# A change to a kernel

A Trainium2 kernel in Tile. Each change is traced through the code before it is run; then its result is given, and at the end why.

## The inputs

From the reference program:

~~~python
D_MODEL = 1024
BATCH = 1
SEQ = 256
DEPTH = 2
CTX_LEN = 256
GRID_W = 64
EPS = 1e-6
MLSTM_HEADS = 4
MLSTM_HEAD_DIM = D_MODEL // 8
MLSTM_WIDTH = MLSTM_HEADS * MLSTM_HEAD_DIM
MLSTM_CHUNK = 128
FORGET_BIAS = 4.0
SGU_GROUPS = 4
SGU_WIDTH = D_MODEL // 4
SGU_CHUNK = 128
CONV_WIDTH = D_MODEL // 4
CONV_K = 31
MIX_WIDTH = MLSTM_WIDTH + SGU_WIDTH + CONV_WIDTH
FFN_HIDDEN = int(math.ceil(8 * D_MODEL / 3 / 256)) * 256
Q_OFF = 0
K_OFF = MLSTM_WIDTH
V_OFF = 2 * MLSTM_WIDTH
O_OFF = 3 * MLSTM_WIDTH
GATE_OFF = 4 * MLSTM_WIDTH
SGU_OFF = GATE_OFF + 4 * MLSTM_HEADS
CONV_OFF = SGU_OFF + 2 * SGU_WIDTH
IN_COLS = CONV_OFF + 2 * CONV_WIDTH
HEAD_DIM = 64
N_HEADS = D_MODEL // HEAD_DIM
HEADS_A = N_HEADS // 2
HEADS_B = N_HEADS - HEADS_A
GQA_GROUP = 4
KV_A = HEADS_A // GQA_GROUP
KV_B = HEADS_B // GQA_GROUP
WINDOW = 128
Q_BLOCK = 128
HEADS_C = D_MODEL // (2 * HEAD_DIM)
FFN_HIDDEN_2 = ((8 * D_MODEL // 3 + 255) // 256) * 256
ROPE_THETA = 10000.0
NEG_INF = -1e30
def setup_inputs(seed=0):
    out = dict(first_inputs(seed))
    for name, value in second_inputs(seed + 1).items():
        if name != "x":
            out[name + "_2"] = value
    return out
def setup_inputs(seed=0):
    import zlib
    import numpy as np
    out = dict(_drawn_inputs(seed))
    spreads = {}
    factors = {'norm1_g': 5.265,
     'mlstm_g': 8.0,
     'sgu_ln_g': 8.0,
     'sgu_ln_b': 8.0,
     'sgu_b': 8.0,
     'conv_b': 8.0,
     'conv_ln_g': 8.0,
     'conv_ln_b': 8.0,
     'norm2_g': 6.511,
     'final_g': 2.76,
     'norm_mix_w_2': 8.0,
     'norm_ffn_w_2': 6.717,
     'ev_qn_a_2': 8.0,
     'ev_kn_a_2': 8.0,
     'ev_qn_b_2': 8.0,
     'ev_kn_b_2': 8.0,
     'ev_sink_a_2': 8.0,
     'od_qn_2': 8.0,
     'od_kn_2': 8.0,
     'od_lq1_2': 64.0,
     'od_lk1_2': 64.0,
     'od_lq2_2': 4.819,
     'od_lk2_2': 53.261,
     'od_subln_2': 64.0}
    for name, (base, spread) in spreads.items():
        noise = np.random.default_rng([zlib.crc32(name.encode()), seed]).standard_normal(out[name].shape)
        drawn = base * np.exp(spread * noise) if base else spread * noise
        out[name] = __import__('jax').numpy.asarray(drawn.astype(out[name].dtype))
    for name, factor in factors.items():
        out[name] = (out[name] * factor).astype(out[name].dtype)
    return out
~~~

## The kernel

This version passes the check below. Parts that the changes do not touch are left out, as marked.

~~~python
import math
from contextlib import ExitStack
import numpy as np
import concourse.bass as bass
import concourse.tile as tile
from concourse import mybir
F32 = mybir.dt.float32
F32R = mybir.dt.float32r
I32 = mybir.dt.int32
AF = mybir.ActivationFunctionType
ALU = mybir.AluOpType
AX = mybir.AxisListType
PSUM = bass.MemoryType.PSUM
D = 1024
KT = 8
T = 512
EPS = 1e-6
HID = 2816
HT = 22
HALF = 11
NEG = -1e30
CTX = (0, 256)
LAT = (256, 512)
ALL = (0, 512)
PV = {}
_off = 0
for _n, _w in (("bq", 4), ("bk", 4), ("bo", 4), ("bu", 2), ("ba", 2), ("bg", 2), ("bi", 1), ("bf", 1),
               ("mg", 4), ("cw", 62), ("cb", 2), ("clg", 2), ("clb", 2)):
    PV[_n] = (_off, _w)
    _off += _w
NPV = _off
RV = {"bv": (0, 512), "bs": (512, 256), "slg": (768, 256), "slb": (1024, 256)}
NRV = 1280
# ... lines 34 to 36 left out
CS = {"ident": (0, 128), "mf": (128, 128), "mb": (256, 128)}
NCS = 384
CG = {"sel": (0, 512), "reset": (512, 512)}
NCG = 1024
GN = {(0, 0, 1): 0, (0, 1, 1): 1, (0, 0, 2): 2, (0, 1, 2): 3, "final": 4,
# ... lines 42 to 44 left out
LOW = -300
SMM = 0
TAIL = 2
HEAD = 2
PTACT = True
MANUAL = False
LATE = 4
RATE = {"ev": 0.6, "evo": 1.5, "od": 1.8}
PE_C = [1, 3, 4]
PACE = {"m1": 1.5, "o": 1.0, "f00": 4.5, "d00": 3.0, "f01": 1.0, "d01": 1.0, "f10": 1.0, "d10": 1.0}
EV = ["k", "v", "qa0", "qa1", "qb0", "qb1"]
OD = ["k0", "q0", "k1", "q1", "k2", "q2", "k3", "q3", "v0", "v1", "v2", "v3"]
class Net:
    def __init__(self, ctx, tc, i, o, dbg=None):
        self.tc, self.nc, self.i, self.o, self.dbg = tc, tc.nc, i, o, dbg or {}
        nc = self.nc
        self.glob = ctx.enter_context(tc.tile_pool(name="glob", bufs=1))
        self.wp = ctx.enter_context(tc.tile_pool(name="wp", bufs=3))
        self.mp = ctx.enter_context(tc.tile_pool(name="mp", bufs=2))
        self.np_ = ctx.enter_context(tc.tile_pool(name="np", bufs=2))
        self.ps = ctx.enter_context(tc.tile_pool(name="ps", bufs=3, space=PSUM))
# ... lines 66 to 69 left out
        self.late = []
        self.bg, self.credit, self.fence = [], 0.0, None
        self.cols = g.tile([128, 4 * KT], F32, name="cols")
        nc.sync.dma_start(out=self.cols, in_=i["ccol"])
        nc.scalar.activation(out=self.cols, in_=self.cols, func=AF.Silu)
        self.cst = g.tile([128, NCS], F32, name="cst")
        nc.sync.dma_start(out=self.cst, in_=i["cst"])
        self.ident = self.C("ident")
        self.gn = g.tile([128, 9, KT], F32, name="gn")
        nc.sync.dma_start(out=self.gn, in_=i["gn"])
        self.mb_t = g.tile([128, 4, 48], F32, name="modb")
        nc.sync.dma_start(out=self.mb_t, in_=i["modb"])
        self.xT = [g.tile([128, T], F32, name=f"xT{k}") for k in range(KT)]
        self.ones = g.tile([128, 128], F32, name="ones")
        nc.vector.memset(self.ones, 1.0)
        self.aH = [g.tile([128, T], F32R, name=f"aH{k}") for k in range(KT)]
        self.aL = [g.tile([128, T], F32R, name=f"aL{k}") for k in range(KT)]
    def C(self, name):
        o, w = CS[name]
        return self.cst[:, o:o + w]
    def cvecs(self, b):
        nc = self.nc
        out = []
        for s in range(2):
            t = self.mp.tile([128, D], F32, tag="cv", name=f"cv{b}{s}")
            nc.sync.dma_start(out=t, in_=self.i["cvec"][2 * b + s:2 * b + s + 1, :].to_broadcast([128, D]))
            nc.scalar.activation(out=t, in_=t, func=AF.Silu)
            out.append(t)
        self.cv = out
    def mod_new(self, b, l):
        self.mod[b, l] = self.glob.tile([128, 2, 48], F32, name=f"mod{b}{l}")
        for w in (1, 2):
            self.modA[b, l, w] = self.glob.tile([128, 2, KT], F32, name=f"modA{b}{l}{w}")
    def mod_gain(self, b, l, c, s):
        wh = 1 if c == 1 else 2
        self.nc.vector.scalar_tensor_tensor(out=self.modA[b, l, wh][:, s, :], in0=self.mvec(b, l, c, s), scalar=1.0,
                                            in1=self.gn[:, GN[b, l, wh], :], op0=ALU.add, op1=ALU.mult)
    def mod_tile(self, b, l, j, streams):
        nc = self.nc
        m = self.mod[b, l]
        w = self.mp.tile([128, D], F32, tag="mw", bufs=2, name=f"mw{b}{l}{j}")
        nc.sync.dma_start(out=w, in_=self.i["modw"][b, l, j])
        for s in streams:
            junk = self.mp.tile([128, D], mybir.dt.bfloat16, tag="junk", bufs=1, name="junk")
            nc.vector.tensor_tensor_reduce(out=junk, in0=w, in1=self.cv[s], scale=1.0, scalar=0.0, op0=ALU.mult, op1=ALU.add,
                                           accum_out=m[:, s, j:j + 1])
        if j % 8 == 7:
            c = j // 8
            for s in streams:
                mv = self.mvec(b, l, c, s)
                nc.vector.tensor_tensor(out=mv, in0=mv, in1=self.mb_t[:, 2 * b + l, 8 * c:8 * c + 8], op=ALU.add)
                if c in (1, 4):
                    self.mod_gain(b, l, c, s)
    def mod_pe(self, c, room=None, between=None):
        nc = self.nc
        pm = self.mm_tile("pm")
        for k in range(KT):
            w = room.tile([128, D], F32, tag="mn", name=f"mn{c}{k}") if room else \
                self.mp.tile([128, D], F32, tag="mw", bufs=2, name=f"mn{c}{k}")
            nc.sync.dma_start(out=w, in_=self.i["modn"][PE_C.index(c), k])
            for h in range(2):
                nc.tensor.matmul(out=pm[32 * h:32 * h + 2, :], lhsT=self.cols[:, 2 * k:2 * k + 2], rhs=w[:, 512 * h:512 * h + 512],
                                 start=k == 0, stop=k == KT - 1)
            if between is not None:
                between(k)
        row = self.mp.tile([128, D], mybir.dt.bfloat16, tag="junk", bufs=1, name="row").bitcast(F32)[0:34, :]
        nc.vector.memset(row, 0.0)
        for h in range(2):
            nc.scalar.copy(out=row[32 * h:32 * h + 2, :], in_=pm[32 * h:32 * h + 2, :])
        p = self.mm_tile("pmt")
        for j in range(4):
            nc.tensor.transpose(out=p[:, 34 * j:34 * j + 34], in_=row[:, 128 * j:128 * j + 128], identity=self.ident[0:34, 0:34])
        pv = p[:, 0:136].rearrange("p (j m) -> p j m", j=4)
        for s in range(2):
            for h in range(2):
                j0 = 8 * c + 4 * h
                nc.vector.tensor_tensor(out=self.mod[0, 0][:, s, j0:j0 + 4], in0=pv[:, :, 32 * h + s], in1=self.mb_t[:, 0, j0:j0 + 4], op=ALU.add)
            if c in (1, 4):
                self.mod_gain(0, 0, c, s)
    def mod_first(self):
        for k in range(KT):
            self.nc.sync.dma_start(out=self.xT[k], in_=self.i["xT"][:, k, :])
        with self.tc.tile_pool(name="mf", bufs=4) as mf:
            self.mod_pe(1, mf, lambda k: self.mod_tile(0, 0, k, (0, 1)))
    def mod_queue(self, b, l, tiles, streams):
        for j in tiles:
            self.bg.append((len(streams), lambda j=j: self.mod_tile(b, l, j, streams)))
    def work(self, n):
        self.credit = min(self.credit + n, 2.0 * n + 2.0)
        while self.bg and self.credit >= self.bg[0][0]:
            c, fn = self.bg.pop(0)
            self.credit -= c
            if self.fence is None or c == 0:
                fn()
            else:
                with self.tc.issue_after(self.fence):
                    fn()
    def flush(self):
        while self.bg:
            self.work(2.0)
    def mvec(self, b, l, c, s):
        return self.mod[b, l][:, s, 8 * c:8 * c + 8]
    def rsq(self, x, n, scale):
        nc = self.nc
        t_ = lambda nm: self.np_.tile([128, 8], F32, tag=nm, name=nm)[:, :n]
        a, u, y = t_("nw_a"), t_("nw_u"), t_("nw_y")
        ts, tt, stt = nc.vector.tensor_scalar, nc.vector.tensor_tensor, nc.vector.scalar_tensor_tensor
        ts(out=a, in0=x, scalar1=scale, scalar2=EPS, op0=ALU.mult, op1=ALU.add)
        ts(out=u.bitcast(I32), in0=a.bitcast(I32), scalar1=1, scalar2=None, op0=ALU.logical_shift_right)
        ts(out=y.bitcast(I32), in0=u.bitcast(I32), scalar1=-1, scalar2=0x5F3759DF, op0=ALU.mult, op1=ALU.add)
        for _ in range(3):
            tt(out=u, in0=y, in1=y, op=ALU.mult)
            stt(out=u, in0=u, scalar=-0.5, in1=a, op0=ALU.mult, op1=ALU.mult)
            stt(out=y, in0=u, scalar=1.5, in1=y, op0=ALU.add, op1=ALU.mult)
        return y
    def rstd_rows(self, sqs, n, scale, pc, pb):
        nc = self.nc
        nt = n // 128
        for t in range(nt):
            for i, sq in enumerate(sqs):
                nc.tensor.matmul(out=pc[:, t:t + 1], lhsT=sq[:, 128 * t:128 * t + 128], rhs=self.ones[:, 0:1],
                                 start=i == 0, stop=i == len(sqs) - 1)
        y = self.rsq(pc[:, :nt], nt, scale)
        dg = self.np_.tile([128, T], F32, tag="dg", bufs=1, name="dg")
        for t in range(nt):
            nc.vector.tensor_scalar(out=dg[:, 128 * t:128 * t + 128], in0=self.ident, scalar1=y[:, t:t + 1], scalar2=None, op0=ALU.mult)
        nc.tensor.matmul(out=pb[:, :n], lhsT=self.ones, rhs=dg[:, :n], start=True, stop=True)
    def rstd(self, src, cols, pc, pb):
# ... lines 198 to 201 left out
        for k in range(KT):
            sq = self.np_.tile([128, 256], F32, tag="sq", bufs=3, name="sq")
            nc.scalar.activation(out=sq[:, :n], in_=src[k][:, c0:c1], func=AF.Square)
            if k == KT - 1:
                break
            if acc is None:
                acc = sq
            else:
                a2 = self.np_.tile([128, 256], F32, tag="sqa", name="sqa")
# ... lines 211 to 213 left out
    def norm(self, src, cols, A, B, room=None):
        nc = self.nc
        c0, c1 = cols
        n = c1 - c0
        with ExitStack() as ctx:
            if room is None:
                pp = ctx.enter_context(self.tc.tile_pool(name="nps", bufs=1, space=PSUM))
                room = lambda nm: pp.tile([128, T], F32, name=nm)
            pc, pb = room("npc"), room("npb")
            self.rstd(src, cols, pc, pb)
            for k in range(KT):
                t = self.np_.tile([128, 256], F32, tag="xn", name="xn")[:, :n]
                hi, lo = self.aH[k][:, c0:c1], self.aL[k][:, c0:c1]
                b = B[:, k:k + 1]
                nc.vector.scalar_tensor_tensor(out=t, in0=src[k][:, c0:c1], scalar=A[:, k:k + 1], in1=pb[:, :n],
                                               op0=ALU.mult, op1=ALU.mult)
                nc.scalar.activation(out=hi, in_=t, func=AF.Identity, bias=b, scale=1.0)
                last = nc.vector.scalar_tensor_tensor(out=lo, in0=t, scalar=b, in1=hi, op0=ALU.add, op1=ALU.subtract)
            self.fence = last.ins
    def split_plain(self, x, hi, lo):
        self.nc.scalar.copy(out=hi, in_=x)
        self.nc.vector.tensor_tensor(out=lo, in0=x, in1=hi, op=ALU.subtract)
    def weights(self, src, n=1024):
        nc = self.nc
        pool, tg = self.wsrc[self.wcount % len(self.wsrc)]
        self.wcount += 1
        kw = {} if not tg else {"bufs": 1}
        raw = pool.tile([128, 1024], F32, tag="raw" + tg, name="raw", **kw)
        nc.sync.dma_start(out=raw[:, :n], in_=src)
        hi = pool.tile([128, 1024], F32R, tag="hi" + tg, name="whi", **kw)
        nc.scalar.copy(out=hi[:, :n], in_=raw[:, :n])
        lo = pool.tile([128, 1024], F32R, tag="lo" + tg, name="wlo", **kw)
        nc.vector.tensor_tensor(out=lo[:, :n], in0=raw[:, :n], in1=hi[:, :n], op=ALU.subtract)
        return hi, lo
    def more_weights(self, pool, n):
        self.wsrc = [(self.wp, "")] * 3 + [(pool, f"x{j}") for j in range(n)]
        self.wcount = 0
    def less_weights(self):
        self.wsrc = [(self.wp, "")]
    def mm3(self, out, wh, wl, xh, xl, start, stop):
        mm = self.nc.tensor.matmul
        mm(out=out, lhsT=wh, rhs=xh, start=start, stop=False)
        mm(out=out, lhsT=wh, rhs=xl, start=False, stop=False)
        mm(out=out, lhsT=wl, rhs=xh, start=False, stop=stop)
    def accA(self, outs, ws, xs, cols, first=True, last=True):
        c0, c1 = cols
        H, L = xs
        n = len(H)
        for k in range(n):
            q = slice(128 * k, 128 * k + 128)
            for out, w in zip(outs, ws):
                self.mm3(out, w[0][:, q], w[1][:, q], H[k][:, c0:c1], L[k][:, c0:c1], first and k == 0, last and k == n - 1)
    def accB(self, out, ws, t):
        for k in range(KT):
            w, q = ws[k // 4], slice(256 * (k % 4), 256 * (k % 4) + 256)
            xh, xl = self.aH[k][:, 128 * t:128 * t + 128], self.aL[k][:, 128 * t:128 * t + 128]
            self.mm3(out, xh, xl, w[0][:, q], w[1][:, q], k == 0, k == KT - 1)
    def mm_tile(self, name="mm"):
        return self.ps.tile([128, T], F32, tag="mm", name=name)
    @staticmethod
    def order(n, colsets, head, tail):
        if len(colsets) == 1:
            return [(j, colsets[0]) for j in range(n)]
        out = [(j, c) for c in colsets for j in range(head)]
        out += [(j, ALL) for j in range(head, n - tail)]
        out += [(j, c) for c in colsets for j in range(n - tail, n)]
        return out
    def residual(self, j, ps, cols, gains):
        nc = self.nc
        c0, c1 = cols
        for s, (a, b) in ((1, CTX), (0, LAT)):
            a, b = max(a, c0), min(b, c1)
            if a < b:
                nc.vector.scalar_tensor_tensor(out=self.xT[j][:, a:b], in0=ps[:, a - c0:b - c0],
                                               scalar=gains[s][:, j:j + 1], in1=self.xT[j][:, a:b],
                                               op0=ALU.mult, op1=ALU.add)
    def out_proj(self, src, colsets, gains, pace, after=None):
        ws = {}
        for j, cols in self.order(KT, colsets, 0, TAIL):
            if j not in ws:
                ws[j] = self.weights(src[j])
            n = cols[1] - cols[0]
            p = self.mm_tile("po")
            self.accA([p[:, :n]], [ws[j]], (self.aH, self.aL), cols)
            self.residual(j, p, cols, gains)
            if after is not None and j == KT - 1 and cols == CTX:
                after()
            self.work(pace)
    def ffn(self, gu, dn, colsets, gains, phase, after=None):
        nc = self.nc
        pace, pace_d = PACE.get("f" + phase, 0), PACE.get("d" + phase, 0)
        both = len(colsets) == 2
        with self.tc.tile_pool(name="ffn", bufs=1) as fp:
            self.more_weights(fp, 2)
            w_h = T if both else 256
            off = 0 if both else 256
            hs = []
            for hf in range(2):
                tg = "" if both else str(hf) + "_"
                hH = [fp.tile([128, w_h], F32R, tag=f"hH{tg}{i}", name=f"hH{i}") for i in range(HALF)]
                hL = [fp.tile([128, w_h], F32R, tag=f"hL{tg}{i}", name=f"hL{i}") for i in range(HALF)]
                hs.append((hH, hL))
                ws = {}
                for i, cols in self.order(HALF, colsets, HEAD if hf == 0 else 0, 0):
                    if i not in ws:
                        ws[i] = [self.weights(gu[hf * HALF + i, e]) for e in range(2)]
                    c0, c1 = cols
                    n = c1 - c0
                    pg, pu = self.mm_tile("pg"), self.mm_tile("pu")
                    xs = (self.aH, self.aL)
                    if i == 0 and hf == 0:
                        self.accA([pg[:, :n], pu[:, :n]], ws[i], xs, cols)
                    else:
                        self.accA([pg[:, :n]], [ws[i][0]], xs, cols)
                        self.accA([pu[:, :n]], [ws[i][1]], xs, cols)
                    sg = fp.tile([128, T], F32, tag="sg", bufs=2, name="sg")
                    nc.scalar.activation(out=sg[:, :n], in_=pg[:, :n], func=AF.Silu)
                    h = fp.tile([128, T], F32, tag="hf", bufs=2, name="hf")
                    nc.vector.tensor_tensor(out=h[:, :n], in0=pu[:, :n], in1=sg[:, :n], op=ALU.mult)
                    self.split_plain(h[:, :n], hH[i][:, c0 - off:c1 - off], hL[i][:, c0 - off:c1 - off])
                    self.work(pace * n / w_h)
                if both:
                    self.down([dn[hf]], colsets, gains, [(hH, hL)], pace_d, hf == 1, after)
            if not both:
                self.down([dn[0], dn[1]], colsets, gains, hs, pace_d, False)
        self.less_weights()
    def down(self, dns, colsets, gains, hs, pace, skew, after=None):
        both = len(colsets) == 2
        ws = {}
        todo = [(q, a, b) for q in range(len(dns)) for a, b in ((0, 6), (6, HALF))]
        for j, cols in (self.order(KT, colsets, 0, TAIL if skew else 0) if both else [(j, LAT) for j in range(KT)]):
            c0, c1 = cols if both else (0, 256)
            p = self.mm_tile("pd")
            for n, (q, a, b) in enumerate(todo):
                if (j, n) not in ws:
                    ws[j, n] = self.weights(dns[q][j][:, 128 * a:128 * b], 128 * (b - a))
                H, L = hs[q]
                self.accA([p[:, :c1 - c0]], [ws[j, n]], (H[a:b], L[a:b]), (c0, c1), n == 0, n == len(todo) - 1)
            self.residual(j, p, cols, gains)
            if skew and after is not None and j == KT - 1 and cols == CTX:
                after()
            self.work(pace)
    def mixer1(self, l, pace):
        nc, tc = self.nc, self.tc
        last = l == 1
        with ExitStack() as ctx:
            mx = ctx.enter_context(tc.tile_pool(name="mx", bufs=1))
            pp = ctx.enter_context(tc.tile_pool(name="pp", bufs=1, space=PSUM))
            pv = mx.tile([128, NPV], F32, name="pv")
            nc.sync.dma_start(out=pv, in_=self.i["pv1"][l])
            sel = mx.tile([128, 512], F32, name="sel")
            nc.sync.dma_start(out=sel, in_=self.i["cstg"][:, 0:512])
            rv = mx.tile([128, NRV], F32, name="rv")
            nc.sync.dma_start(out=rv, in_=self.i["rv1"][l:l + 1, :].to_broadcast([128, NRV]))
            sgb = mx.tile([128, 2, 128], F32, name="sgb")
            nc.sync.dma_start(out=sgb, in_=self.i["sgub"][l])
            sws = mx.tile([128, 4, 128], F32, name="sws")
            nc.sync.dma_start(out=sws, in_=self.i["sguw"][l])
            def V(name, j=0):
                return pv[:, PV[name][0] + j:PV[name][0] + j + 1]
            def R(name):
                return rv[:, RV[name][0]:RV[name][0] + RV[name][1]]
            def temp(name):
                return mx.tile([128, T], F32, tag="tmp", bufs=2, name=name)
            qT = mx.tile([128, 4, T], F32, name="qT")
            kT = mx.tile([128, 4, T], F32, name="kT")
            va = mx.tile([128, 4, 4, 129], F32, name="va")
            nc.vector.memset(va[:, :, :, 128:129], 1.0)
            so = [mx.tile([128, T], F32, name=f"so{h}") for h in range(4)]
            uT = [mx.tile([128, T], F32, name=f"uT{h}") for h in range(2)]
            vs = mx.tile([128, 4, 256], F32, name="vs")
            cv = [mx.tile([128, T], F32, name=f"cv{h}") for h in range(2)]
            pc = [mx.tile([128, 286], F32, name=f"pc{h}") for h in range(2)]
            px0 = mx.tile([128, 4, 94], F32, name="px0")
            px1 = mx.tile([128, 640], F32, name="px1")
            if not last:
                for h in range(2):
                    nc.vector.memset(pc[h][:, 0:15], 0.0)
# ... lines 392 to 396 left out
            RT = mx.tile([128, T], F32, name="RT")
            MW = mx.tile([128, T], F32, name="MW")
            cols = mx.tile([128, 4, 100], F32, name="cols")
            en = mx.tile([128, 4, 36], F32, name="en")
            xc = LAT if last else ALL
            c0, c1 = xc
            n_x = c1 - c0
            toks = (2, 3) if last else (0, 1, 2, 3)
            def interior(j):
                lat = px0[:, :, 15:79] if j == 0 else px1[:, 192:448].rearrange("p (r w) -> p r w", r=4)
                return pc[j][:, 15:271], lat
            def rows4(ap):
                return ap.rearrange("p (r w) -> p r w", r=4)
# ... lines 410 to 461 left out
            with tc.tile_pool(name="gp", bufs=1) as gp:
                G = gp.tile([36, T], F32, name="G")
                FG = gp.tile([36, T], F32, name="FG")
                reset = gp.tile([36, T], F32, name="reset")
# ... lines 466 to 473 left out
                tmp = gp.tile([36, T], F32, name="g_t")
# ... lines 475 to 480 left out
                bc = gp.tile([36, T], F32, name="bc")
# ... lines 482 to 486 left out
                d0 = gp.tile([36, T], F32, name="d0")
# ... lines 488 to 491 left out
                M = MW[0:36, :]
# ... lines 493 to 498 left out
                mi = gp.tile([36, 4], F32, name="mi")
# ... lines 500 to 506 left out
                for c in range(4):
                    p = self.ps.tile([128, T], F32, tag="aux", bufs=1, name="ptr")
# ... lines 509 to 511 left out
            tp = ctx.enter_context(tc.tile_pool(name="tp", bufs=1))
            Cst = [tp.tile([128, 4, 129], F32, name=f"Cst{d_}") for d_ in range(2)]
            hs, sts = {}, {}
            def tokens(c):
                return slice(128 * c, 128 * c + 128)
            def big(name, bufs=2):
                return tp.tile([128, 4, 128], F32, tag=name, bufs=bufs, name=name)
            def step(c, d_, first, update, output):
# ... lines 520 to 522 left out
                def spread(r):
                    pb = pp.tile([128, 4, 128], F32, tag="bc", name="pb")
                    for h in range(4):
                        nc.tensor.matmul(out=pb[:, h, :], lhsT=sel[r:r + 4, 128 * h:128 * h + 128], rhs=MW[r:r + 4, tokens(c)],
                                         start=True, stop=True)
                    return pb
                pb = spread(row)
                E = big("E")
# ... lines 531 to 535 left out
                if not first:
# ... lines 537 to 539 left out
                    dec = tp.tile([128, 4], F32, tag="dec", bufs=2, name="dec")
                    nc.vector.tensor_copy(out=dec, in_=wb[:, :, tl])
                if update:
                    p = self.ps.tile([128, T], F32, tag="aux", bufs=1, name="pkn")
# ... lines 544 to 548 left out
                if output:
                    if c not in sts:
                        sts.clear()
                        st = pp.tile([128, 4, 128], F32, tag="st", name="st")
# ... lines 553 to 559 left out
                    nm = pp.tile([128, 4, 256], F32, tag="nu", name="nm")
# ... lines 561 to 564 left out
                    den = tp.tile([128, 4], F32, tag="den", bufs=2, name="den")
# ... lines 566 to 576 left out
                if update:
                    U = pp.tile([128, 4, 256], F32, tag="nu", name="U")
# ... lines 579 to 586 left out
            def post(c):
# ... lines 588 to 590 left out
                ss = tp.tile([128, 4], F32, tag="pss", bufs=2, name="pss")
# ... lines 592 to 594 left out
                p = self.ps.tile([128, T], F32, tag="aux", bufs=1, name="pht")
# ... lines 596 to 601 left out
            def taps(ct, out, src_, ks_):
                for n_, k_ in enumerate(ks_):
                    w = V("cw", ct * 31 + k_)
                    if n_ == 0:
                        nc.vector.tensor_scalar(out=out, in0=src_(k_), scalar1=w, scalar2=V("cb", ct), op0=ALU.mult, op1=ALU.add)
                    else:
                        stt(out=out, in0=src_(k_), scalar=w, in1=out, op0=ALU.mult, op1=ALU.add)
            def conv(ct):
                if not last:
                    taps(ct, cv[ct][:, 0:256], lambda k_: pc[ct][:, k_:k_ + 256], range(31))
                if ct == 0:
                    taps(0, rows4(cv[0][:, 256:512]), lambda k_: px0[:, :, k_:k_ + 64], range(31))
                else:
                    taps(1, cv[1][:, 256:512], lambda k_: px1[:, 64 * (k_ - 12):64 * (k_ - 12) + 256], range(12, 19))
            def conv_norm():
                p = self.ps.tile([128, T], F32, tag="aux", bufs=1, name="pcm")
# ... lines 618 to 625 left out
                pc_ = self.ps.tile([128, T], F32, tag="aux", bufs=1, name="pcv")
                pb_ = pp.tile([128, T], F32, tag="bc", name="pcb")
# ... lines 628 to 631 left out
            def sgu_norm():
# ... lines 633 to 635 left out
                mv = tp.tile([128, 4, 2], F32, name="mv")
                for t in toks:
                    st6 = tp.tile([128, 6], F32, tag="st6", bufs=2, name="st6")
# ... lines 639 to 647 left out
            def sgu_mix(ct):
                p = self.ps.tile([128, T], F32, tag="aux", bufs=1, name="psg")
# ... lines 650 to 673 left out
            def mods():
                if not last:
                    for c in PE_C[1:]:
                        with tc.high_priority(offset=LOW):
                            self.mod_pe(c)
# ... lines 679 to 683 left out
    def rows2(self, mx):
        rows = mx.tile([128, NR2], F32, name="rows")
        self.nc.sync.dma_start(out=rows, in_=self.i["rv2"].to_broadcast([128, NR2]))
        self.rot = mx.tile([128, 256], F32, name="rot")
        self.nc.sync.dma_start(out=self.rot, in_=self.i["rot"])
        return rows
    def tables(self, mx, rows, names, tag, scale=1.0):
        nc = self.nc
        n = len(names)
        C = mx.tile([128, 2, n, 64], F32, name=f"tC{tag}")
        S = mx.tile([128, 2, n, 64], F32, name=f"tS{tag}")
        W = mx.tile([128, n, 64], F32, name=f"tW{tag}")
# ... lines 696 to 705 left out
        if n == 1:
            C, S, W = C.to_broadcast([128, 2, 4, 64]), S.to_broadcast([128, 2, 4, 64]), W.to_broadcast([128, 4, 64])
        return C, S, W.unsqueeze(1).to_broadcast([128, 2, 4, 64])
    def ahead(self, srcs):
        nxt = None
        for src in srcs:
            w, nxt = nxt, self.weights(src)
            if w is not None:
                yield w
        yield nxt
# ... lines 716 to 730 left out
    def fill_late(self, n):
        fs, self.late = self.late[:n], self.late[n:]
        for f in fs:
            for _ in f():
                yield 0.43
    def stream(self, *parts):
        for part in parts:
            n, had = 0, len(self.late)
            for c in part:
                yield c
                n += 1
                if n == LATE and had:
                    yield from self.fill_late(had)
            if had and n < LATE:
                yield from self.fill_late(had)
    def weave(self, main, fill, rate):
        debt = 0.0
        for c in main:
            debt += c * rate
            while debt > 0.0:
                d = next(fill, None)
                if d is None:
                    break
                debt -= d
    def drain(self, fill):
        for _ in fill:
            pass
    @staticmethod
    def pipe(units):
        seq = []
        for u in list(units) + [None] * 4:
            seq.append(u)
            for st, lag in ((0, 0), (1, 2), (2, 3), (3, 4)):
                if len(seq) > lag and seq[-1 - lag] is not None:
                    f, cost = seq[-1 - lag][st]
                    if f is not None:
                        f()
                        yield cost
    def qk(self, mx, pp, p, tab, rotate, kind, dst):
        nc = self.nc
        C, S, W = tab
        sq = mx.tile([128, 8, 64], F32, tag="q_sq", bufs=1, name="q_sq")
        nc.scalar.activation(out=sq, in_=p.rearrange("p (g d) -> p g d", d=64), func=AF.Square)
        ss = mx.tile([128, 8], F32, tag="q_ss", bufs=2, name="q_ss")
        nc.vector.tensor_reduce(out=ss, in_=sq, axis=AX.X, op=ALU.add)
        y = self.rsq(ss, 8, 1.0 / 64.0)
        t1 = mx.tile([128, 8, 64], F32, tag="q_t1", bufs=2, name="q_t1")
# ... lines 778 to 787 left out
        if kind == "q":
            st = mx.tile([128, 8, 2, 64], F32R, tag="q_st", bufs=2, name="q_st")
            nc.scalar.copy(out=st[:, :, 0, :], in_=t1)
            nc.vector.tensor_tensor(out=st[:, :, 1, :], in0=t1, in1=st[:, :, 0, :], op=ALU.subtract)
            def late():
                for t in range(2):
                    self.turned(pp, [st[:, 4 * t + h, :, :] for h in range(4)], dst[:, :, 128 * t:128 * t + 128])
                    yield
            return late
        sts = []
        for t in range(2):
            st = mx.tile([128, 4, 4, 64], F32R, tag="q_st", bufs=2, name="k_st")
# ... lines 800 to 803 left out
        def late():
            for t in range(2):
                for e in range(2):
                    self.turned(pp, [sts[t][:, h, 2 * e:2 * e + 2, :] for h in range(4)], dst[e][:, :, 128 * t:128 * t + 128])
                    yield
        return late
    def turn_tile(self, pp, name):
        self.tcount = 1 - self.tcount
        if self.tcount:
            return pp.tile([128, 4, 128], F32, tag="pt", name=name)
        return self.ps.tile([128, T], F32, tag="aux", bufs=1, name=name).rearrange("p (h d) -> p h d", h=4)
    def turned(self, pp, srcs, dst):
        nc = self.nc
        pt = self.turn_tile(pp, "ptq")
        for h, a in enumerate(srcs):
            nc.tensor.transpose(out=pt[:, h, :], in_=a.bitcast(F32).rearrange("p e d -> p (e d)"), identity=self.ident)
        nc.scalar.copy(out=dst, in_=pt)
    def scores(self, pp, q, ks, n):
        self.scount += 1
        S = self.mm_tile("S") if SMM and self.scount % SMM == 0 else pp.tile([128, T], F32, tag="S", bufs=2, name="S")
        nc = self.nc
        nc.tensor.matmul(out=S[:, :n], lhsT=q, rhs=ks[0][:, :n], start=True, stop=False)
        nc.tensor.matmul(out=S[:, :n], lhsT=q, rhs=ks[1][:, :n], start=False, stop=True)
        return S
    def transposed(self, mx, pp, P, nk, on_act):
        nc = self.nc
        pt = self.turn_tile(pp, "ptp")
        for kc in range(nk):
            nc.tensor.transpose(out=pt[:, kc, :], in_=P[:, 128 * kc:128 * kc + 128], identity=self.ident)
        PT = mx.tile([128, 4, 128], F32, tag="P", bufs=5, name="PT")
        (nc.scalar.copy if on_act else nc.vector.tensor_copy)(out=PT[:, :nk, :], in_=pt[:, :nk, :])
        return PT
    def even(self):
        nc, tc = self.nc, self.tc
        with ExitStack() as ctx:
            mx = ctx.enter_context(tc.tile_pool(name="mx", bufs=1))
            pp = ctx.enter_context(tc.tile_pool(name="pp", bufs=1, space=PSUM))
# ... lines 841 to 845 left out
            nsink = mx.tile([128, 8], F32, name="nsink")
            nc.vector.tensor_scalar(out=nsink, in0=sink, scalar1=-1.0, scalar2=None, op0=ALU.mult)
            ks = [mx.tile([128, 4, T], F32R, name=f"ks{e}") for e in range(2)]
            vN = mx.tile([128, 4, 256], F32, name="vN")
            y32 = [mx.tile([128, T], F32, name=f"y32_{k}") for k in range(KT)]
# ... lines 851 to 854 left out
            def chunk(nme, toks):
                if nme[0] == "q" and nme not in qs:
                    qs[nme] = mx.tile([128, 4, T], F32R, tag="qs", bufs=2, name="qs")
                def done(pr, p):
                    sl = slice(256 * pr, 256 * pr + 256)
                    if nme == "v":
                        nc.scalar.copy(out=vN[:, 2 * pr:2 * pr + 2, :], in_=p.rearrange("p (t d) -> p t d", t=2))
                    elif nme == "k":
                        return self.qk(mx, pp, p, tabs["k"], pr == 1, "k", [k_[:, :, sl] for k_ in ks])
                    else:
                        return self.qk(mx, pp, p, tabs[nme[:2]], pr == 1, "q", qs[nme][:, :, sl])
                return self.chunk(ws, toks, done)
            mf, mb = self.C("mf"), self.C("mb")
            def units(g, t):
                nk = 2 if t < 2 else 4
                n = 128 * nk
                G = {}
                def unit(e):
                    h = 4 * g + e
                    U = {}
                    def first():
                        if e == 0:
                            G["sm"] = mx.tile([128, 4], F32, tag="sm", bufs=3, name="sm")
                            G["nm"] = mx.tile([128, 4], F32, tag="nmx", bufs=3, name="nmx")
                        S = self.scores(pp, qs[EV[2 + g]][:, e, 128 * t:128 * t + 128], [k_[:, g, :] for k_ in ks], n)
# ... lines 880 to 886 left out
                        U["P"] = mx.tile([128, T], F32, tag="P", bufs=5, name="P")
                        nc.scalar.activation(out=U["P"][:, :n], in_=S[:, :n], func=AF.Exp, bias=m1, scale=1.0,
                                             accum_out=G["sm"][:, e:e + 1])
                    def second():
                        U["PT"] = self.transposed(mx, pp, U["P"], nk, PTACT or e % 2)
                    def third():
                        if e == 0:
                            G["po"] = pp.tile([128, 4, 64], F32, tag="po", name="pov")
# ... lines 895 to 901 left out
                        if g < 2:
                            es = mx.tile([128, 4], F32, tag="es", bufs=2, name="es")
# ... lines 904 to 907 left out
                        G["oN"] = mx.tile([128, 4, 64], F32, tag="oN", bufs=2, name="oN")
                        nc.vector.tensor_tensor(out=G["oN"], in0=po, in1=sm.unsqueeze(2).to_broadcast([128, 4, 64]), op=ALU.mult)
                    def fourth():
                        pt = self.turn_tile(pp, "pto")
                        for a in range(2):
                            nc.tensor.transpose(out=pt[:, a, :], in_=G["oN"][:, 2 * a:2 * a + 2, :].rearrange("p h d -> p (h d)"),
                                                identity=self.ident)
                            nc.scalar.copy(out=y32[2 * g + a][:, 128 * t:128 * t + 128], in_=pt[:, a, :])
                    return (first, 0.11 * nk), (second, 0.06 * nk), (third, 0.21 * nk), (fourth if e == 3 else None, 0.15)
                return [unit(e) for e in range(4)]
            def split(cols):
                c0, c1 = cols
                for k in range(KT):
                    self.split_plain(y32[k][:, c0:c1], self.aH[k][:, c0:c1], self.aL[k][:, c0:c1])
            with ExitStack() as man:
# ... lines 923 to 935 left out
                self.layer_norm(1, 0, 2, CTX, lambda nm: pp.tile([128, T], F32, tag="S", bufs=2, name=nm))
                self.drain(self.out_stream(ws, range(KT), LAT, self.gains(1, 0, 1)))
    def out_stream(self, ws, js, cols, gains):
        n = cols[1] - cols[0]
        for j in js:
            p = self.mm_tile("po")
            w = next(ws)
            for k in range(KT):
                q = slice(128 * k, 128 * k + 128)
                self.mm3(p[:, :n], w[0][:, q], w[1][:, q], self.aH[k][:, cols[0]:cols[1]], self.aL[k][:, cols[0]:cols[1]], k == 0, k == KT - 1)
                if k % 2:
                    yield 0.64
            self.residual(j, p, cols, gains)
    def odd(self):
        nc, tc = self.nc, self.tc
        lam_init = 0.8 - 0.6 * math.exp(-0.3 * 1)
        with ExitStack() as ctx:
            mx = ctx.enter_context(tc.tile_pool(name="mx", bufs=1))
            pp = ctx.enter_context(tc.tile_pool(name="pp", bufs=1, space=PSUM))
            rows = self.rows2(mx)
            tabs = {"k": self.tables(mx, rows, ("ok",), "k"), "q": self.tables(mx, rows, ("oq",), "q", 0.125)}
            lam = mx.tile([128, 2], F32, name="lam")
            lj = mx.tile([128, 64], F32, name="lj")
# ... lines 959 to 963 left out
            nlam = mx.tile([128, 1], F32, name="nlam")
            nc.vector.tensor_tensor(out=nlam, in0=lam[:, 1:2], in1=lam[:, 0:1], op=ALU.subtract)
            nc.vector.tensor_scalar(out=nlam, in0=nlam, scalar1=-lam_init, scalar2=None, op0=ALU.add)
            sub = mx.tile([128, 128], F32, name="sub")
            o, w_ = R2["sub"]
            nc.vector.tensor_scalar(out=sub, in0=rows[:, o:o + w_], scalar1=1.0 - lam_init, scalar2=None, op0=ALU.mult)
            y32 = [mx.tile([128, 256], F32, name=f"y32_{k}") for k in range(KT)]
            lim = float(np.finfo(np.float32).max) / 4096.0
            K = {}
            ws = self.ahead([self.i["win3"][2 * OD.index(f"{n}{j}") + e] for j in range(4) for n in "kqv" for e in range(2)]
                            + [self.i["wout"][3][j] for j in range(KT)])
            def chunk(nme, j):
                sl = lambda pr: slice(256 * pr, 256 * pr + 256)
                if nme == "k":
                    ks = K["k", j] = [mx.tile([128, 4, T], F32R, tag=f"ks{e}", bufs=2 if e == 0 else 1, name=f"ks{e}") for e in range(2)]
                    return self.chunk(ws, (0, 1, 2, 3), lambda pr, p: self.qk(mx, pp, p, tabs["k"], pr == 1, "k", [k_[:, :, sl(pr)] for k_ in ks]))
                if nme == "q":
                    q = K["q", j] = mx.tile([128, 4, 256], F32R, tag="qs", bufs=1, name="qs")
                    return self.chunk(ws, (2, 3), lambda pr, p: self.qk(mx, pp, p, tabs["q"], True, "q", q))
                vN = K["v", j] = mx.tile([128, 4, 256], F32, tag="vN", bufs=2, name="vN")
                def done(pr, p):
                    nc.scalar.copy(out=vN[:, 2 * pr:2 * pr + 2, :], in_=p.rearrange("p (t d) -> p t d", t=2))
                return self.chunk(ws, (0, 1, 2, 3), done)
            def units(j, t):
                G = {}
                def unit(e):
                    U = {"P": []}
                    def first(a):
                        if a == 0:
                            U["sm"] = mx.tile([128, 2], F32, tag="sm", bufs=4, name="sm")
                            U["nm"] = mx.tile([128, 2], F32, tag="nmx", bufs=4, name="nmx")
                        S = self.scores(pp, K["q", j][:, 2 * e + a, 128 * t:128 * t + 128], [k_[:, 2 * e + a, :] for k_ in K["k", j]], T)
                        m1 = U["nm"][:, a:a + 1]
                        nc.vector.tensor_reduce(out=m1, in_=S, axis=AX.X, op=ALU.max, negate=True)
                        P = mx.tile([128, T], F32, tag="P", bufs=5, name="P")
                        nc.scalar.activation(out=P, in_=S, func=AF.Exp, bias=m1, scale=1.0, accum_out=U["sm"][:, a:a + 1])
                        U["P"].append(P)
                        if a == 0:
                            return
# ... lines 1003 to 1007 left out
                    def second():
                        U["PT"] = self.transposed(mx, pp, U["P"][0], 4, True)
                    def third():
                        if e == 0:
                            G["po"] = pp.tile([128, 2, 128], F32, tag="po", name="pov")
# ... lines 1013 to 1018 left out
                        ab = mx.tile([128, 2, 128], F32, tag="ab", bufs=1, name="ab")
# ... lines 1020 to 1022 left out
                        ss = mx.tile([128, 2], F32, tag="o_ss", bufs=2, name="o_ss")
                        nc.vector.tensor_reduce(out=ss, in_=ab, axis=AX.X, op=ALU.add)
                        ok = mx.tile([128, 2], F32, tag="o_ok", bufs=2, name="o_ok")
# ... lines 1026 to 1029 left out
                        oN = G["oN"] = mx.tile([128, 2, 128], F32, tag="oN", bufs=2, name="oN")
                        nc.vector.tensor_tensor(out=oN, in0=po, in1=ok.unsqueeze(2).to_broadcast([128, 2, 128]), op=ALU.mult)
                        nc.vector.tensor_tensor(out=oN, in0=oN, in1=sub.unsqueeze(1).to_broadcast([128, 2, 128]), op=ALU.mult)
                    def fourth():
                        pt = self.turn_tile(pp, "pto")
                        for a in range(2):
                            nc.tensor.transpose(out=pt[:, a, :], in_=G["oN"][:, a, :], identity=self.ident)
                            nc.scalar.copy(out=y32[2 * j + a][:, 128 * t:128 * t + 128], in_=pt[:, a, :])
                    no = (None, 0.0)
                    return [((lambda: first(0)), 0.43), no, no, no], [((lambda: first(1)), 0.43), (second, 0.21), (third, 0.86), (fourth if e else None, 0.15)]
                return [x for e in range(2) for x in unit(e)]
            with ExitStack() as man:
# ... lines 1042 to 1052 left out
                for k in range(KT):
                    self.split_plain(y32[k], self.aH[k][:, 256:512], self.aL[k][:, 256:512])
                self.drain(self.out_stream(ws, range(KT), LAT, self.gains(1, 1, 1)))
    def layer_norm(self, b, l, which, cols, room=None):
        sh = 0 if which == 1 else 3
        s = 1 if cols == CTX else 0
        self.norm(self.xT, cols, self.modA[b, l, which][:, s, :], self.mvec(b, l, sh, s), room)
    def gains(self, b, l, which):
        c = 2 if which == 1 else 5
        return [self.mvec(b, l, c, s) for s in range(2)]
    def dumpx(self, name):
        if name in self.dbg:
            for k in range(KT):
                self.nc.sync.dma_start(out=self.dbg[name][:, k, :], in_=self.xT[k])
    def dumpa(self, name):
        if name in self.dbg:
            for k in range(KT):
                for a in range(0, T, 256):
                    t = self.np_.tile([128, 256], F32, tag="xn", name="dbg")
                    self.nc.vector.tensor_tensor(out=t, in0=self.aH[k][:, a:a + 256], in1=self.aL[k][:, a:a + 256], op=ALU.add)
                    self.nc.sync.dma_start(out=self.dbg[name][:, k, a:a + 256], in_=t)
    def run(self, stop=None):
        nc, i = self.nc, self.i
        both = [CTX, LAT]
        for b in range(2):
            for l in range(2):
                self.mod_new(b, l)
        self.cvecs(0)
        self.mod_first()
        self.mod_queue(0, 0, range(16, 24), (0, 1))
        for c in both:
            self.layer_norm(0, 0, 1, c)
        self.mixer1(0, PACE["m1"])
        self.flush()
        self.mod_queue(0, 0, range(40, 48), (0, 1))
        self.mod_queue(0, 1, range(0, 16), (0, 1))
        self.mod_queue(0, 1, range(16, 48), (0,))
        self.bg.append((0, lambda: self.cvecs(1)))
        self.mod_queue(1, 0, range(48), (0, 1))
        self.mod_queue(1, 1, range(0, 16), (0, 1))
        self.mod_queue(1, 1, range(16, 48), (0,))
        self.out_proj(i["wout"][0], both, self.gains(0, 0, 1), PACE["o"], lambda: self.layer_norm(0, 0, 2, CTX))
        self.layer_norm(0, 0, 2, LAT)
        self.ffn(i["wgu"][0], i["wdn"][0], both, self.gains(0, 0, 2), "00", lambda: self.layer_norm(0, 1, 1, CTX))
        self.dumpx("x00")
        if stop == "x00":
            return
        self.layer_norm(0, 1, 1, LAT)
        self.dumpa("h01")
        self.mixer1(1, 0)
        self.dumpa("y01")
        for k in range(KT):
            nc.sync.dma_start(out=self.xT[k][:, 0:256], in_=i["ctx2T"][:, k, :])
        self.out_proj(i["wout"][1], [LAT], self.gains(0, 1, 1), 0)
        self.layer_norm(0, 1, 2, LAT)
        self.layer_norm(1, 0, 1, CTX)
        self.ffn(i["wgu"][1], i["wdn"][1], [LAT], self.gains(0, 1, 2), "01")
# ... lines 1110 to 1112 left out
        with self.tc.tile_pool(name="nps", bufs=1, space=PSUM) as pp:
            pc = pp.tile([128, T], F32, name="npc")
            pb = pp.tile([128, T], F32, name="npb")
            self.rstd(self.xT, LAT, pc, pb)
            for k in range(KT):
                nc.vector.scalar_tensor_tensor(out=self.xT[k][:, 256:512], in0=self.xT[k][:, 256:512],
                                               scalar=self.gn[:, GN["final"], k:k + 1], in1=pb[:, :256], op0=ALU.mult, op1=ALU.mult)
        self.dumpx("xf")
        self.layer_norm(1, 0, 1, LAT)
        self.dumpa("h10")
        self.even()
        self.dumpx("xa10")
        self.layer_norm(1, 0, 2, LAT)
        self.ffn(i["wgu"][2], i["wdn"][2], both, self.gains(1, 0, 2), "10", lambda: self.layer_norm(1, 1, 1, CTX))
        self.dumpx("x10")
        if stop == "x10":
            return
        self.flush()
        self.layer_norm(1, 1, 1, LAT)
        self.odd()
        self.layer_norm(1, 1, 2, LAT)
        self.ffn(i["wgu"][3], i["wdn"][3], [LAT], self.gains(1, 1, 2), "11")
        for k in range(KT):
            nc.sync.dma_start(out=self.o["out"][:, k, :], in_=self.xT[k][:, 256:512])
def lay(inp):
    f = lambda n: np.asarray(inp[n], dtype=None)
    out = {}
    tT = lambda a: a.T.reshape(KT, 128, -1).transpose(1, 0, 2)
    out["xT"] = np.concatenate([tT(f("ctx")[0]), tT(f("x")[0])], axis=2)
    out["ctx2T"] = tT(f("ctx_2")[0])
# ... lines 1143 to 1149 left out
    out["modb"] = mb.transpose(2, 0, 1)
    col = lambda v: v.reshape(-1, 128).T
    gn = [f("norm1_g")[0], f("norm1_g")[1], f("norm2_g")[0], f("norm2_g")[1], f("final_g"),
          f("norm_mix_w_2")[0], f("norm_mix_w_2")[1], f("norm_ffn_w_2")[0], f("norm_ffn_w_2")[1]]
# ... lines 1154 to 1171 left out
    cl = np.tile(np.arange(64, dtype=np.float32), rows)
# ... lines 1173 to 1177 left out
    out["rot"] = np.concatenate([cc, ss], axis=1)
    chunk = lambda w: w.reshape(KT, 128, -1).transpose(1, 0, 2)
    halves = lambda w: chunk(w).reshape(128, 2, 1024).transpose(1, 0, 2)
    Q, K, V, O, GT, SG, CV = 0, 512, 1024, 1536, 2048, 2064, 2576
    base = {"q": Q, "k": K, "o": O, "u": SG, "a": CV, "g": CV + 256}
    wins, pvs, rvs = [], [], []
    for l in range(2):
        w, b = f("w_in")[l], f("b_in")[l]
        zw, zb = np.zeros((D, 28), np.float32), np.zeros((28,), np.float32)
        gi = lambda n: w[:, GT + 4 * n:GT + 4 * n + 4]
        bi = lambda n: b[GT + 4 * n:GT + 4 * n + 4]
        gates = np.concatenate([gi(0), zw, gi(2), zw, gi(1), zw, gi(3), zw], axis=1)
        def tile_(t):
            if t == "gates":
                return gates
            o = base[t[0]] + 128 * int(t[1])
            return w[:, o:o + 128]
        arr = []
        for t in IN1:
# ... lines 1197 to 1199 left out
            else:
                arr.append(chunk(tile_(t)).reshape(128, 1024))
        wins.append(np.stack(arr))
        z92 = np.zeros((92,), np.float32)
# ... lines 1204 to 1237 left out
def build(tc, i, o, dbg=None, stop=None):
    with ExitStack() as ctx:
        Net(ctx, tc, i, o, dbg).run(stop)
def kernel(**inputs):
# ... lines 1242 to 1245 left out
    for name, a in lay(inputs).items():
        arrays["in_" + name] = a
        i[name] = nc.dram_tensor("in_" + name, a.shape, mybir.dt.from_np(a.dtype), kind="ExternalInput").ap()
    o = {"out": nc.dram_tensor("out_0", (128, KT, 256), F32, kind="ExternalOutput").ap()}
# ... lines 1250 to 1255 left out
~~~

## The check

Each version is built for the chip and then run in the instruction-level simulator with its race detector on. The run must end, and the outputs must be finite and agree with the reference within bounds. A version can fail by a data race, a semaphore race, a deadlock, NaN or inf, wrong values, a read of memory that it has not written, or a refusal by the build. The simulator fills memory that was never written with NaN and refuses most reads of bytes that still belong to an earlier tile. Tile gives a tile its slot at its first write; tiles of one tag take their slots in the order in which the code first writes them, while other ready work may be reordered; a deadlock over slots is found when the kernel is built.

## Change 1, to the kernel above

~~~diff
--- before.py
+++ after.py
@@ -44,6 +44,7 @@
        "o0", "o1", "o2", "o3"]
 LOW = -300
 SMM = 0
+STOP = 2
 TAIL = 2
 HEAD = 2
 PTACT = True
@@ -51,7 +52,7 @@
 LATE = 4
 RATE = {"ev": 0.6, "evo": 1.5, "od": 1.8}
 PE_C = [1, 3, 4]
-PACE = {"m1": 1.5, "o": 1.0, "f00": 4.5, "d00": 3.0, "f01": 1.0, "d01": 1.0, "f10": 1.0, "d10": 1.0}
+PACE = {"m1": 1.5, "o": 1.0, "f00": 3.8, "d00": 2.0, "f01": 2.2, "d01": 2.0, "f10": 1.0, "d10": 1.0}
 EV = ["k", "v", "qa0", "qa1", "qb0", "qb1"]
 OD = ["k0", "q0", "k1", "q1", "k2", "q2", "k3", "q3", "v0", "v1", "v2", "v3"]
 class Net:
@@ -153,20 +154,20 @@
             self.mod_pe(1, mf, lambda k: self.mod_tile(0, 0, k, (0, 1)))
     def mod_queue(self, b, l, tiles, streams):
         for j in tiles:
-            self.bg.append((len(streams), lambda j=j: self.mod_tile(b, l, j, streams)))
+            self.bg.append((len(streams), lambda j=j: self.mod_tile(b, l, j, streams), (b, l, j // 8)))
     def work(self, n):
         self.credit = min(self.credit + n, 2.0 * n + 2.0)
         while self.bg and self.credit >= self.bg[0][0]:
-            c, fn = self.bg.pop(0)
+            c, fn, _ = self.bg.pop(0)
             self.credit -= c
             if self.fence is None or c == 0:
                 fn()
             else:
                 with self.tc.issue_after(self.fence):
                     fn()
-    def flush(self):
-        while self.bg:
-            self.work(2.0)
+    def need(self, key):
+        while any(x[2] == key for x in self.bg):
+            self.bg.pop(0)[1]()
     def mvec(self, b, l, c, s):
         return self.mod[b, l][:, s, 8 * c:8 * c + 8]
     def rsq(self, x, n, scale):
@@ -335,6 +336,8 @@
                 if both:
                     self.down([dn[hf]], colsets, gains, [(hH, hL)], pace_d, hf == 1, after)
             if not both:
+                if after is not None:
+                    after()
                 self.down([dn[0], dn[1]], colsets, gains, hs, pace_d, False)
         self.less_weights()
     def down(self, dns, colsets, gains, hs, pace, skew, after=None):
@@ -352,7 +355,8 @@
             self.residual(j, p, cols, gains)
             if skew and after is not None and j == KT - 1 and cols == CTX:
                 after()
-            self.work(pace)
+            if j < KT - STOP:
+                self.work(pace)
     def mixer1(self, l, pace):
         nc, tc = self.nc, self.tc
         last = l == 1
@@ -1055,10 +1059,12 @@
                 self.drain(self.out_stream(ws, range(KT), LAT, self.gains(1, 1, 1)))
     def layer_norm(self, b, l, which, cols, room=None):
         sh = 0 if which == 1 else 3
+        self.need((b, l, sh + 1))
         s = 1 if cols == CTX else 0
         self.norm(self.xT, cols, self.modA[b, l, which][:, s, :], self.mvec(b, l, sh, s), room)
     def gains(self, b, l, which):
         c = 2 if which == 1 else 5
+        self.need((b, l, c))
         return [self.mvec(b, l, c, s) for s in range(2)]
     def dumpx(self, name):
         if name in self.dbg:
@@ -1083,11 +1089,10 @@
         for c in both:
             self.layer_norm(0, 0, 1, c)
         self.mixer1(0, PACE["m1"])
-        self.flush()
         self.mod_queue(0, 0, range(40, 48), (0, 1))
         self.mod_queue(0, 1, range(0, 16), (0, 1))
         self.mod_queue(0, 1, range(16, 48), (0,))
-        self.bg.append((0, lambda: self.cvecs(1)))
+        self.bg.append((0, lambda: self.cvecs(1), None))
         self.mod_queue(1, 0, range(48), (0, 1))
         self.mod_queue(1, 1, range(0, 16), (0, 1))
         self.mod_queue(1, 1, range(16, 48), (0,))
@@ -1105,8 +1110,7 @@
             nc.sync.dma_start(out=self.xT[k][:, 0:256], in_=i["ctx2T"][:, k, :])
         self.out_proj(i["wout"][1], [LAT], self.gains(0, 1, 1), 0)
         self.layer_norm(0, 1, 2, LAT)
-        self.layer_norm(1, 0, 1, CTX)
-        self.ffn(i["wgu"][1], i["wdn"][1], [LAT], self.gains(0, 1, 2), "01")
+        self.ffn(i["wgu"][1], i["wdn"][1], [LAT], self.gains(0, 1, 2), "01", lambda: self.layer_norm(1, 0, 1, CTX))
         self.dumpx("x01")
         if stop == "x01":
             return
@@ -1127,7 +1131,6 @@
         self.dumpx("x10")
         if stop == "x10":
             return
-        self.flush()
         self.layer_norm(1, 1, 1, LAT)
         self.odd()
         self.layer_norm(1, 1, 2, LAT)
~~~

### Trace

1. The hunks, in order.
 - `STOP = 2` is a new module constant. It touches no memory.
 - `PACE` lowers f00 and d00 and raises f01 and d01. This shifts where `mod_tile` calls fall (tags `mw`, `junk`; tiles `mod`, `modA`).
 - `bg` entries get a third field `(b, l, j // 8)`, `work` unpacks three values, and `flush` is replaced by `need(key)`.
 - `ffn` calls `after()` before `down` when there is one column set.
 - `down` skips `work` for j = 6 and 7.
 - `layer_norm` and `gains` call `need`.
 - `run` loses two `flush` calls, and the `cvecs(1)` entry gets the key None. `layer_norm(1, 0, 1, CTX)` moves into ffn "01" as `after` (aH/aL columns 0:256, pool `nps` in PSUM, tags `sq`, `dg`, `xn`).

2. Tuple shape. The printed producers are `mod_queue` and `self.bg.append((0, lambda: self.cvecs(1), None))`, both with three fields. `work` reads `c, fn, _`, and its loop test reads `self.bg[0][0]`. `need` reads `x[2]` and calls `pop(0)[1]()`. The comparison `None == key` is False, so it does no harm. `mod_queue` binds j by default argument, so late calls use the right index. All printed uses agree.

3. Do the keys cover what is read? Tile j fills `m[:, s, j:j+1]`. At `j % 8 == 7` the bias is added, and for c in (1, 4) `mod_gain` writes `modA`. `need((b,l,c))` pops while any entry with that key remains, so the tile 8c+7 is included. `layer_norm` reads `modA` from c = 1 or 4 and `mvec` at c = 0 or 3, but waits only for sh+1. Could c = 0 or 3 still be queued? The queues that hold c = 0 or 3 are `range(0, 16)`, `range(16, 48)` and `range(48)`, always ascending and popped from the front. Chunk sh is therefore gone before chunk sh+1.

4. Block (0,0). `mod_first` writes c = 1 through `mod_pe` and c = 0 through `between` (j = 0..7). `mod_queue(0, 0, range(16, 24), ...)` holds c = 2. c = 3 and 4 come from `mods` over `PE_C[1:]`, and c = 5 is queued after the mixer. With the first `flush` gone, tiles of c = 2 may remain when `out_proj` is called. Its argument `self.gains(0, 0, 1)` is evaluated before the body and runs `need((0,0,2))`, and the leftovers are first in the list. `layer_norm(0,0,2,...)` needs (0,0,4), which is never queued, so the loop ends at once and `mods` has traced those writes inside the mixer. Before ffn "00", `gains(0,0,2)` pops through tile 47.

5. Costs by hand, later part. After the mixer the queue costs 16 for (0,0) c = 5, 32 + 32 for (0,1), 0 for cvecs, 96 for (1,0), and 32 + 32 for (1,1). The total is 240, plus any leftover.
 `out_proj` makes 6 + 4 = 10 calls at 1.0, giving 10. In ffn "00" each half of the hidden width adds 11 × 3.8 = 41.8, so 83.6. The two `down` passes add 6 × 2.0 each, so 24. The running sum is about 118, which is past the 80 of (0,1) and about 19 tiles into (1,0).
 ffn "01" adds 22 × 2.2 = 48.4 before `after`, about 166. The key (1,0,1) ends at 80 + 32 = 112, so `need((1,0,1))` finds nothing. Its `down` adds 12, about 178, against 176 for the end of (1,0). That margin is thin, and the credit cap or a remainder may leave a few tiles over. `self.gains(1, 0, 1)`, `layer_norm(1, 0, 2, ...)` and `gains(1, 0, 2)` each call `need`, so the margin affects speed only.
 ffn "10" adds 22 + 12 = 34, about 212. Its callback needs (1,1,1), which ends at 208, and forces it if it is missing.

6. The second `flush` stood before `layer_norm(1,1,1,LAT)`. Now about 28 tiles of (1,1), stream 0, may survive into `odd`. Who writes c = 2 before `out_stream` reads it? The argument `self.gains(1, 1, 1)` is evaluated before the generator starts. c = 3 and 4 come with `layer_norm(1,1,2,LAT)`, and c = 5 with `gains(1,1,2)`. These tiles compute stream 0 only. The residual for LAT uses `gains[0]`, because the CTX branch has a = 256, b = 256 and fails `a < b`. No unwritten stream-1 element is read.

7. `cvecs(1)` replaces `self.cv`, and the lambdas read `self.cv` when called. Could a (0,1) tile be traced after the replacement, or a (1,0) tile before it? Only pops from index 0 exist, in both `work` and `need`, so the switch stays between the two blocks. The two `cv` slots are released after the block-0 readers, all of which are traced earlier.

8. The moved norm. Its inputs are xT columns 0:256, loaded from `ctx2T` before `out_proj`; nothing printed from there to the callback writes those columns, since both residuals run on LAT. It writes aH/aL 0:256. The gate and up products of ffn "01" read aH/aL at 256:512 through `cols` = LAT. `down` reads `hs` with (0, 256), that is hH/hL rather than aH. Does the early or late write clobber a reader of the old CTX half? Block (0,1)'s `out_proj` and ffn both run on LAT, and mixer1(1) comes earlier in the trace, so the tile dependency covers it. The next printed use of the CTX half is after `layer_norm(1,0,1,LAT)`. The final-norm block touches only xT[:, 256:512].

9. Space for that norm. `self.ps` holds three `mm` banks plus one `aux` bank, and `nps` adds two [128, 512] fp32 tiles of 2 KiB each, one bank apiece. That makes 6 of 8 banks, with no `pp` pool open in `ffn`. The both-columns path already opens the same `nps` inside `down`. `np_` is allocated for the whole run, so SBUF does not grow. `more_weights` and `less_weights` still bracket the call.

10. Could the new places close a cycle over slots? A `mod_tile` takes `mw` (2 slots) and `junk` (1 slot), reads `cv`, writes `mod`, and lets go. In `down`'s callback at (7, CTX), the weights of j = 6 and 7 are held: 2 chunks each, 4 of 3 + 2 sources. The forced tile takes no `raw`, `hi` or `lo` slot and waits on none of them. The new callback in ffn "01" runs before `down` has taken any weight, and after the last gate product is traced. The same holds for tiles forced at the end of `odd`: they wait on their own DMA, on `cv` and on earlier `mod_tile` work, and take no `raw`, `hi` or `lo` slot.

11. The fence. `issue_after(self.fence)` adds an edge to an instruction traced earlier. After the move the fence is the CTX norm's last vector instruction, which depends on xT, modA and its own statistics, all earlier. Tiles from `need` carry no fence, which removes edges only. Fenced tiles queued later in `down` cannot be ancestors of that norm. Dropping `work` at j = 6, 7 removes instructions from between residuals and takes no wait with it, since Tile derives waits from tile accesses.

12. Unseen lines. Parts of `even`, `odd`, `chunk` and the end of `mixer1` are left out, so a remaining `flush` or two-field append there cannot be excluded. The printed lines show none.

13. Weighing. No operand, dtype or instruction form is new, and the arithmetic is the same in another place. The riskiest new access is the read of `mod`/`modA` for (1,1) c ≥ 2 with both flushes gone. It is closed by `self.need((b, l, c))` and `self.need((b, l, sh + 1))`, evaluated before each read over a first-in-first-out list. The moved CTX norm is closed by its column range being disjoint from ffn "01". The forecast is that the version passes.

Verdict before the run: it passes the check (chance of passing: 90 in 100).

### Result

The version passed the check.

## Why change 1 passed

A near version read memory that it had not written, or went out of bounds:

~~~text
RuntimeError: Attempt to read data for sbuf tensor modA111_115 (id: 45) accessed memory that's uninitialized
~~~

From that version to this one:

~~~diff
--- before.py
+++ after.py
@@ -45,5 +45,5 @@
 LOW = -300
 SMM = 0
-STOP = 3
+STOP = 2
 TAIL = 2
 HEAD = 2
@@ -53,5 +53,5 @@
 RATE = {"ev": 0.6, "evo": 1.5, "od": 1.8}
 PE_C = [1, 3, 4]
-PACE = {"m1": 1.5, "o": 1.0, "f00": 4.5, "d00": 3.0, "f01": 1.0, "d01": 1.0, "f10": 1.0, "d10": 1.0}
+PACE = {"m1": 1.5, "o": 1.0, "f00": 3.8, "d00": 2.0, "f01": 2.2, "d01": 2.0, "f10": 1.0, "d10": 1.0}
 EV = ["k", "v", "qa0", "qa1", "qb0", "qb1"]
 OD = ["k0", "q0", "k1", "q1", "k2", "q2", "k3", "q3", "v0", "v1", "v2", "v3"]
@@ -155,9 +155,9 @@
     def mod_queue(self, b, l, tiles, streams):
         for j in tiles:
-            self.bg.append((len(streams), lambda j=j: self.mod_tile(b, l, j, streams)))
+            self.bg.append((len(streams), lambda j=j: self.mod_tile(b, l, j, streams), (b, l, j // 8)))
     def work(self, n):
         self.credit = min(self.credit + n, 2.0 * n + 2.0)
         while self.bg and self.credit >= self.bg[0][0]:
-            c, fn = self.bg.pop(0)
+            c, fn, _ = self.bg.pop(0)
             self.credit -= c
             if self.fence is None or c == 0:
@@ -166,7 +166,7 @@
                 with self.tc.issue_after(self.fence):
                     fn()
-    def flush(self):
-        while self.bg:
-            self.work(2.0)
+    def need(self, key):
+        while any(x[2] == key for x in self.bg):
+            self.bg.pop(0)[1]()
     def mvec(self, b, l, c, s):
         return self.mod[b, l][:, s, 8 * c:8 * c + 8]
@@ -1060,8 +1060,10 @@
     def layer_norm(self, b, l, which, cols, room=None):
         sh = 0 if which == 1 else 3
+        self.need((b, l, sh + 1))
         s = 1 if cols == CTX else 0
         self.norm(self.xT, cols, self.modA[b, l, which][:, s, :], self.mvec(b, l, sh, s), room)
     def gains(self, b, l, which):
         c = 2 if which == 1 else 5
+        self.need((b, l, c))
         return [self.mvec(b, l, c, s) for s in range(2)]
     def dumpx(self, name):
@@ -1088,9 +1090,8 @@
             self.layer_norm(0, 0, 1, c)
         self.mixer1(0, PACE["m1"])
-        self.flush()
         self.mod_queue(0, 0, range(40, 48), (0, 1))
         self.mod_queue(0, 1, range(0, 16), (0, 1))
         self.mod_queue(0, 1, range(16, 48), (0,))
-        self.bg.append((0, lambda: self.cvecs(1)))
+        self.bg.append((0, lambda: self.cvecs(1), None))
         self.mod_queue(1, 0, range(48), (0, 1))
         self.mod_queue(1, 1, range(0, 16), (0, 1))
@@ -1131,5 +1132,4 @@
         if stop == "x10":
             return
-        self.flush()
         self.layer_norm(1, 1, 1, LAT)
         self.odd()
~~~

The easiest place to break is the callback `lambda: self.layer_norm(1, 1, 1, CTX)` in ffn "10". It reads `modA[1, 1, 1]`, written only when tile 15 of block (1,1) is traced, at queue cost 16 + 64 + 96 + 32 = 208.

The near version had only pacing to get there. With `STOP = 3` and the old `PACE`, the work traced before that callback is 10 (`out_proj`) + 99 + 30 (ffn "00") + 22 + 5 (ffn "01") + 22 + 10 (ffn "10") = 198. The few units of credit the cap allows cannot close the gap of 10. Its message names `modA111`. The CTX callback is the reader, because the only other printed reader of `modA[1, 1, 1]`, the later LAT norm, came after `self.flush()`.

The new version's pacing gives 10 + 83.6 + 24 + 48.4 + 12 + 22 + 12 = 212, only 4 above 208. The tiles that `gains(0, 0, 2)` forces cost no credit, so all 16 units of (0,0) c = 5 are gone after the 10 of `out_proj`, and about 218 units are traced before the callback. The guarantee is `self.need((b, l, sh + 1))` in `layer_norm`: it pops the first-in-first-out list until no tile with that key is left, whatever the pace. With the last `flush` gone, about 22 tiles can remain (240 less 218), and the same call in `gains` and `layer_norm` forces each chunk before it is read. The rule (a read must follow a traced write) comes from the check and the message; the counts come from the code.

On a chip. No chip run of this version is shown, and a pass in the simulator leaves that open.

The trace in hindsight. The forecast was right. Step 3 decided it: keys cover whole chunks of eight tiles and the list is popped only from the front. Step 5 has the right queue cost, 208 for key (1,1,1), and the right pace alone, about 212, and names `need` as what forces a missing tile. Step 6 closes the leftovers after the second `flush`.

Two counts are off, without effect on the verdict. Step 5 leaves out the tiles that `need` pops without credit (step 4 has `gains(0, 0, 2)` forcing the queue through tile 47), so its running sums after `out_proj` are about 6 too low and the margin at the end of (1,0) is about 184 against 176, not 178. For the same reason the 28 surviving tiles of step 6 are about 22. Step 12 leaves open whether unseen lines of `even`, `odd`, `chunk` or the end of `mixer1` still call `flush` or append two fields; the pass settles that for the path that ran. Step 4 rests partly on left-out lines of the mixer, where leftovers of c = 2 depend on unseen `work` calls. The pass also settles the slot doubt of step 10 for this build.

To carry over. When background work is paced by credit and the pace or number of `work` calls changes, add up the credit before each early reader and compare it with the queue cost of the tile it needs. Where a keyed `need` precedes the read, check instead that the key covers every chunk read and that the list is popped in order.
